# A change to a kernel

A Trainium2 kernel in raw Bass. Each change is traced through the code before it is run; then its result is given, and at the end why.

## The inputs

From the reference program:

~~~python
D_MODEL = 1024
BATCH = 1
SEQ = 256
DEPTH = 1
MLSTM_HEADS = 4
MLSTM_HEAD_DIM = D_MODEL // 8
MLSTM_WIDTH = MLSTM_HEADS * MLSTM_HEAD_DIM
HGRN_HEADS = 4
HGRN_HEAD_DIM = D_MODEL // 8
HGRN_WIDTH = HGRN_HEADS * HGRN_HEAD_DIM
MIX_WIDTH = MLSTM_WIDTH + HGRN_WIDTH
CONV_WIDTH = 4
MLSTM_CHUNK = 64
HGRN_CHUNK = 16
D_FF = ((8 * D_MODEL // 3 + 255) // 256) * 256
FFN_RESIDUAL_WEIGHT = 0.5
EPS = 1e-6
N_MOD = 9
M_NEG = -1e30
PROJ_SPLITS = [MLSTM_WIDTH, MLSTM_WIDTH, MLSTM_WIDTH, MLSTM_WIDTH, 2 * MLSTM_HEADS,
               HGRN_WIDTH, HGRN_WIDTH, HGRN_WIDTH, HGRN_WIDTH]
PROJ_WIDTH = sum(PROJ_SPLITS)
PROJ_IDX = list(np.cumsum(PROJ_SPLITS)[:-1])
CHUNK = 64
Q_BLOCK = 128
FOX_HEADS = 8
FOX_HEAD_DIM = 64
FOX_WIDTH = FOX_HEADS * FOX_HEAD_DIM
RWKV_HEADS = 8
RWKV_HEAD_DIM = 64
RWKV_WIDTH = RWKV_HEADS * RWKV_HEAD_DIM
W_LORA = 64
A_LORA = 64
G_LORA = 128
GN_EPS = 64e-5
PEER_HEADS = 8
PEER_N_KEYS = 128
PEER_N_EXPERTS = PEER_N_KEYS * PEER_N_KEYS
def setup_inputs(seed=0):
    out = dict(first_inputs(seed))
    for name, value in second_inputs(seed + 1).items():
        if name != "x":
            out[name + "_2"] = value
    return out
def setup_inputs(seed=0):
    import zlib
    import numpy as np
    out = dict(_drawn_inputs(seed))
    spreads = {}
    factors = {'ffn1_pre_g': 3.673,
     'ffn1_post_g': 4.79,
     'mix_post_g': 2.893,
     'mlstm_conv_b': 8.0,
     'mlstm_norm_g': 3.788,
     'hgrn_norm_g': 3.726,
     'ffn2_pre_g': 4.123,
     'ffn2_post_g': 5.045,
     'fox_f_bias_2': 35.128,
     'rwkv_w2_2': 8.0,
     'rwkv_k_k_2': 44.794,
     'rwkv_k_a_2': 4.348,
     'rwkv_ln_g_2': 5.377,
     'rwkv_ln_b_2': 45.225,
     'ln1_b_2': 3.945,
     'ln2_b_2': 5.685}
    for name, (base, spread) in spreads.items():
        noise = np.random.default_rng([zlib.crc32(name.encode()), seed]).standard_normal(out[name].shape)
        drawn = base * np.exp(spread * noise) if base else spread * noise
        out[name] = __import__('jax').numpy.asarray(drawn.astype(out[name].dtype))
    for name, factor in factors.items():
        out[name] = (out[name] * factor).astype(out[name].dtype)
    return out
~~~

## The kernel

This version passes the check below. Parts that the changes do not touch are left out, as marked.

~~~python
from contextlib import ExitStack
import concourse.bass as bass
import numpy as np
from concourse import mybir
ALU = mybir.AluOpType
ACT = mybir.ActivationFunctionType
F32 = mybir.dt.float32
F32R = mybir.dt.float32r
FP16 = mybir.dt.float16
U32 = mybir.dt.uint32
AX_X = mybir.AxisListType.X
P = 128
S, D, F = 256, 1024, 2816
TT, KT, FT = S // P, D // P, F // P
N_MOD = 9
# ... lines 16 to 77 left out
    at, where = 0, {}
# ... lines 79 to 82 left out
class Count:
    def __init__(self):
        self.n, self.term = 0, None
    def at(self, n):
        return n if self.term is None else self.term + n
class Banks:
    def __init__(self, banks, done, free):
        self.banks, self.done, self.free = banks, done, free
        self.filled, self.emptied = Count(), Count()
    def take(self, pe):
# ... lines 93 to 95 left out
        return self.banks[(c.n - 1) % 4]
# ... lines 97 to 102 left out
    def get(self, eng):
        c = self.emptied
        eng.wait_ge(self.done, c.at(c.n + 1))
        c.n += 1
        return self.banks[(c.n - 1) % 4]
    def through(self, eng):
        c = self.emptied
        eng.wait_ge(self.free, c.at(c.n + 4))
def loop(eng, total, unroll, body, counts):
    passes = total // unroll
    if passes > 1:
        starts = [c.n for c, _ in counts]
# ... lines 115 to 126 left out
def program(nc, dram, out, where):
    ctx = ExitStack()
    with ctx:
        sems = {}
        stream = dram["stream"]
        def sem(name):
            if name not in sems:
                sems[name] = ctx.enter_context(nc.semaphore(name))
            return sems[name]
        def sb(name, shape, dt=F32):
            return ctx.enter_context(nc.sbuf_tensor(name, shape, dt))
        sizes = {"arena3": FT * S, "arena4": 6 * D, "arena5": 7 * D, "arena1": N_MOD * D, "arena2": 6 * D}
        shared = {"ring": SLOTS * CHUNK, "yT": KT * S, "yb": TT * D, "field": sum(sizes.values()), "tiny": 512}
# ... lines 140 to 142 left out
        ring_flat_r, yT_r, yb_r, arena1_r, arena2_r, arena3_r, arena4_r, arena5_r, tiny_r = [
            rounded[name] for name in ("ring", "yT", "yb", "arena1", "arena2", "arena3", "arena4", "arena5", "tiny")]
        ring_flat, yT_flat, yb, field, tiny = [sb(name, [P, n]) for name, n in shared.items()]
# ... lines 146 to 149 left out
        yb = yb[:, :].rearrange("p (t d) -> p t d", t=TT)
# ... lines 151 to 154 left out
        n_const = max(b for _, b in where["const"].values())
# ... lines 156 to 159 left out
        n_cols = max(b for _, b in where["cols"].values())
# ... lines 161 to 164 left out
        xh = sb("xh", [P, TT, D])
        small = sb("small", [P, 512])
        banks = [ctx.enter_context(nc.psum_tensor(f"bank{i}", [P, 512], F32)) for i in range(8)]
        A = Banks(banks[:4], sem("act_bank_filled"), sem("act_bank_free"))
        V = Banks(banks[4:], sem("dve_bank_filled"), sem("dve_bank_free"))
        mod = arena1[:, :].rearrange("p (m d) -> p m d", m=N_MOD)
# ... lines 171 to 175 left out
        def halves(*places):
            return [arena[:, at:at + HALF] for arena, at in places]
        top_slots = {
            "ffn": [halves((arena4_r, 2048), (arena4_r, 3072)), halves((arena4_r, 4096), (arena4_r, 5120)),
                    halves((arena2_r, 0), (arena2_r, 1024))],
            "mix": [halves((arena5_r, 0), (arena5_r, 1024)), halves((arena5_r, 2048), (arena5_r, 3072)),
                    None, halves((arena2_r, 0), (arena2_r, 1024))],
            "mix2": [halves((arena2_r, 3072), (arena2_r, 4096)), halves((arena2_r, 5120), (arena4_r, 5120))],
# ... lines 184 to 187 left out
            "peer": [halves((arena3_r, 0), (arena3_r, 1024)), halves((arena3_r, 2048), (arena3_r, 3072))]}
        own_at = {"mix": ((arena2, arena2_r, 3072), halves((arena2_r, 5120), (arena5_r, 5632))),
                  "ffn2": ((arena5, arena5_r, 0), top_slots["ffn"][0]),
                  "mix2": ((arena2, arena2_r, 2048), halves((arena2_r, 4096), (arena4_r, 1024))),
                  "peer": ((arena5, arena5_r, 4096), top_slots["peer"][0])}
        def own_chunk(tag):
            (place, place_r, at), tops = own_at[tag]
            return place[:, at:at + CHUNK], place_r[:, at:at + CHUNK], tops
        def top_slot(stage, i):
            if stage in ("w_out", "w_o"):
                return top_slots[stage][i]
            special = {("mix", 15): 3, ("ffn", FT + FT // 2 - 1): 2}
            return top_slots[stage][special.get((stage, i), i % 2)]
        hT_top = arena5_r[:, 0:FT * S].rearrange("p (f s) -> p f s", s=S)
        act_junk = arena4[:, 0:D]
# ... lines 203 to 212 left out
        def v(ins):
            v_steps.n += 1
            ins.then_inc(sem("dve_step"), 1)
            nc.vector.wait_ge(sem("dve_step"), v_steps.at(v_steps.n))
        def a(ins):
            a_steps.n += 1
            ins.then_inc(sem("act_step"), 1)
            nc.scalar.wait_ge(sem("act_step"), a_steps.at(a_steps.n))
        def next_chunk(pe):
            g = chunks.n
            n = 16 * (g // SLOTS + 1)
            pe.wait_ge(landed[g % SLOTS], n if chunks.term is None else chunks.term * (16 // SLOTS) + n)
# ... lines 225 to 237 left out
        def top_chunk_act(act, gap=0):
            g = top_chunks.n
            n = 16 * (g // SLOTS + 1)
            act.wait_ge(landed[g % SLOTS], n if top_chunks.term is None else top_chunks.term * (16 // SLOTS) + n)
# ... lines 242 to 246 left out
        def rest_chunk_dve(dve, parts=range(2)):
# ... lines 248 to 252 left out
            for i in parts:
                top = slot_of("dve")[i]
                half = slice(i * HALF, (i + 1) * HALF)
                done = 2 * c.n - 1 + i
                dve.wait_ge(sem("weight_top_ready"), done if c.term is None else c.term * 2 + done)
# ... lines 258 to 270 left out
        def own_top_act(act, tag):
            whole, _, tops = own_chunk(tag)
            act.wait_ge(sem(f"own_landed_{tag}"), 16)
            for i, top in enumerate(tops):
                nc.scalar.copy(top, whole[:, i * HALF:(i + 1) * HALF]).then_inc(sem(f"own_top_{tag}"), 1)
        def own_rest_pool(pool, tag):
            whole, rest, tops = own_chunk(tag)
            for i, top in enumerate(tops):
                half = slice(i * HALF, (i + 1) * HALF)
                pool.wait_ge(sem(f"own_top_{tag}"), i + 1)
                nc.gpsimd.tensor_tensor(rest[:, half], whole[:, half], top.bitcast(F32), ALU.subtract
                                        ).then_inc(sem(f"own_split_{tag}"), 1)
        def split_dve(top, rest, x):
            v(nc.vector.tensor_copy(top, x))
            return nc.vector.tensor_tensor(rest, x, top.bitcast(F32), ALU.subtract)
        def three_passes(pe, bank, stays, moves, start, stop):
            (s_top, s_rest), (m_top, m_rest) = stays, moves
            first = pe.matmul(bank, s_top, m_top, start=start, stop=False)
            pe.matmul(bank, s_top, m_rest, start=False, stop=False)
            return first, pe.matmul(bank, s_rest, m_top, start=False, stop=stop)
        def root_act(n):
            roots["act"] += 1
            nc.scalar.wait_ge(root_asked, roots["act"])
            nc.scalar.activation(small[:, 64:64 + n], small[:, 0:n], ACT.Sqrt).then_inc(root_done, 1)
        def rstd_dve(dst, ss, n, scale, eps, meanwhile=None):
            roots["dve"] += 1
            nc.vector.tensor_scalar(small[:, 0:n], ss, scale, eps, ALU.mult, ALU.add).then_inc(root_asked, 1)
            if meanwhile is not None:
                meanwhile()
# ... lines 300 to 315 stand in the diff
        def norm_root_act(act, t, ready, value):
            act.wait_ge(ready, value)
            a(nc.scalar.activation(act_junk, xh[:, t, :], ACT.Square, accum_out=small[:, 394 + t:395 + t]))
            nc.scalar.activation(small[:, 396 + t:397 + t], small[:, 394 + t:395 + t], ACT.Sqrt, bias=eps_col,
                                 scale=1.0 / D).then_inc(sem("norm_root"), 1)
        def inverse_root_dve(t):
            norm_roots["dve"] += 1
            nc.vector.wait_ge(sem("norm_root"), norm_roots["dve"])
            v(nc.vector.reciprocal(small[:, 398 + t:399 + t], small[:, 396 + t:397 + t]))
            return small[:, 398 + t:399 + t]
        def scaled_dve(t, sc):
            rstd = inverse_root_dve(t)
            v(nc.vector.scalar_tensor_tensor(yb[:, t, :], xh[:, t, :], rstd, mod[:, sc, :], ALU.mult, ALU.mult))
        def ahead_dve(dve, t, sc, tag):
            dve.wait_ge(sem(f"sum_{tag}"), t + 1)
            nc.vector.tensor_tensor(yb[:, t, :], xh[:, t, :], mod[:, sc, :], ALU.mult)
        def normed_dve(t, sh, tag):
            rstd = inverse_root_dve(t)
            for n in range(2):
# ... lines 335 to 354 stand in the diff
                halves_added["act"] += 1
                act.wait_ge(sem("half_added"), halves_added["act"])
                total = small[:, 400 + 2 * t:402 + 2 * t]
                a(nc.scalar.activation(act_junk[:, 0:512], xh[:, t, n * 512:(n + 1) * 512], ACT.Identity,
                                       accum_out=total[:, n:n + 1]))
                if n == 0:
                    a(nc.scalar.activation(small[:, 404 + t:405 + t], total[:, 0:1], ACT.Identity, scale=-1.0 / D))
                else:
                    less = small[:, 406 + t:407 + t]
                    means["act"] += 1
                    nc.scalar.activation(less, total[:, 1:2], ACT.Identity, bias=small[:, 404 + t:405 + t], scale=-1.0 / D
                                         ).then_inc(sem("mean_known"), 1)
                    act.wait_ge(sem("mean_known"), means["act"])
                    a(nc.scalar.activation(act_junk, xh[:, t, :], ACT.Square, bias=less,
                                           accum_out=small[:, 394 + t:395 + t]))
                    nc.scalar.activation(small[:, 396 + t:397 + t], small[:, 394 + t:395 + t], ACT.Sqrt,
                                         bias=ln_eps_col, scale=1.0 / D).then_inc(sem("norm_root"), 1)
        def layer_sum_dve(dve, t, n, first, need):
            at = slice(n * 512, (n + 1) * 512)
            dve.wait_ge(V.done, first + need[t][n])
            nc.vector.scalar_tensor_tensor(xh[:, t, at], xh[:, t, at], ALPHA, V.banks[(first + 2 * t + n) % 4][:, :],
                                           ALU.mult, ALU.add).then_inc(sem("half_added"), 1)
            halves_added["dve"] += 1
            V.emptied.n += 1
        def centred_dve(dve, t, gain):
            means["dve"] += 1
            dve.wait_ge(sem("mean_known"), means["dve"])
            nc.vector.scalar_tensor_tensor(yb[:, t, :], xh[:, t, :], small[:, 406 + t:407 + t], gain, ALU.add, ALU.mult)
        def layer_out_dve(t, shift, tag):
            rstd = inverse_root_dve(t)
            for n in range(2):
                at = slice(n * 512, (n + 1) * 512)
                nc.vector.scalar_tensor_tensor(xh[:, t, at], yb[:, t, at], rstd, shift[:, at], ALU.mult, ALU.add
                                               ).then_inc(sem(f"y_{tag}"), 1)
        def layer_banks_free_dve(dve):
# ... lines 390 to 415 stand in the diff
            for t in range(TT):
                busy_pe(pe, A, WAITED[tag][t])
                for k in range(0, KT, 4):
                    pe.wait_ge(sem(ready or f"y_{tag}"), 2 * t + k // 4 + 1 if tag in IN_HALVES else t + 1)
                    bank = A.take(pe)
                    for j in range(4):
                        ins = pe.transpose(bank[:, j * P:(j + 1) * P], src[:, t, (k + j) * P:(k + j + 1) * P],
                                           ident)
                    ins.then_inc(A.done, 1)
            if WAITED[tag][2]:
                busy_pe(pe, V, WAITED[tag][2])
        def turn_split_act(act, tokens=range(TT)):
            for t in tokens:
                for k in range(0, KT, 4):
                    bank = A.get(act)
                    nc.scalar.copy(y_top[:, t, k:k + 4, :], bank[:, :].rearrange("p (j s) -> p j s", j=4)
                                   ).then_inc(sem("y_top_ready"), 1)
        turns = Count()
        def turn_split_dve(dve, first_bank, parts=range(2 * TT)):
            for i in parts:
                t, k = i // 2, i % 2 * 4
                turns.n += 1
                dve.wait_ge(sem("y_top_ready"), turns.n)
                bank = A.banks[(first_bank + i) % 4]
                nc.vector.tensor_tensor(y_rest[:, t, k:k + 4, :], bank[:, :].rearrange("p (j s) -> p j s", j=4),
                                        y_top[:, t, k:k + 4, :].bitcast(F32), ALU.subtract).then_inc(A.free, 1)
        def moving_pe(pe, queue, k_tiles=KT, src=None):
            src = yT if src is None else src
# ... lines 444 to 454 left out
        def staying_pe(pe, queue, src=None):
            src = yT if src is None else src
# ... lines 457 to 488 left out
        def own_split_pe(pe, queue, tag):
            turned = turned_at[tag] + 8
            _, rest, tops = own_chunk(tag)
# ... lines 492 to 496 left out
            for j in range(2):
                for k in range(KT):
                    if j == 0 and k == KT // 2:
                        pe.wait_ge(A.free, turned)
                    at = slice(j * P, (j + 1) * P)
                    _, last = three_passes(pe, bank[:, j * S:(j + 1) * S].rearrange("p (t s) -> p t s", t=TT),
# ... lines 503 to 505 left out
        def output_pe(pe, stage, tag):
            chunk_at[stage] = chunks.n
            split_stage("pe", stage)
            four = [V.take(pe) for _ in range(4)]
# ... lines 510 to 539 left out
        BEHIND = {"ffn1": (10, 11), "mix": (16, 17)}
# ... lines 541 to 556 left out
        def first_sum_pe(pe, bank, tile, queue=A):
            pe.matmul(bank[:, :], cst("ones"), partial(tile), start=True, stop=True).then_inc(queue.done, 1)
        def first_turn_pe(pe, bank, i):
            t, k = i % 2, i // 2 * 4
            pe.wait_ge(sem("y_ffn1"), i + 1)
            for j in range(4):
                ins = pe.transpose(bank[:, j * P:(j + 1) * P], yb[:, t, (k + j) * P:(k + j + 1) * P], ident)
# ... lines 564 to 615 left out
        def first_turn_act(act, i):
            t, k = i % 2, i // 2 * 4
            act.wait_ge(V.done, FIRST_TURNS[i] + 1)
            bank = V.banks[FIRST_TURNS[i] % 4]
            nc.scalar.copy(y_top[:, t, k:k + 4, :], bank[:, :].rearrange("p (j s) -> p j s", j=4)
                           ).then_inc(sem("y_top_ready"), 1)
        def ada_act(act):
# ... lines 623 to 627 left out
            for tile in FIRST_ROWS[:2]:
                ada_groups_act(act, tile)
                ada_sum_act(act, tile)
                mark(f"row{tile}", A.free, 4 + A.emptied.n)
# ... lines 632 to 639 left out
        def ada_dve(dve):
# ... lines 641 to 646 left out
            for n, tile in enumerate(FIRST_ROWS[:2]):
                at = slice(n * 512, (n + 1) * 512)
                await_mark(dve, f"row{tile}")
                ins = nc.vector.scalar_tensor_tensor(mod[:, SC1, at], mod[:, SC1, at], 1.0, gains[:, 0, at], ALU.add, ALU.mult)
# ... lines 651 to 653 left out
            for n in range(2):
                bank = V.get(dve)
                at = slice(n * 512, (n + 1) * 512)
                for t in range(TT):
                    ins = nc.vector.scalar_tensor_tensor(yb[:, t, at], bank[:, :], 1.0 / 32, yb[:, t, at], ALU.mult, ALU.add
                                                         ).then_inc(sem("y_ffn1"), 1)
                dve.wait_ge(sem("y_ffn1"), 2 * n + 2)
                nc.vector.memset(small[:, 510:511], 0.0).then_inc(V.free, 1)
# ... lines 662 to 680 left out
        def late_groups_act(act, where):
            A.through(act)
            ada_groups_act(act, BEHIND[where][1])
        def ada_behind_sums_act(act, where):
            for tile in BEHIND[where]:
                ada_sum_act(act, tile)
            mark(f"rows_behind_{where}", A.free, 4 + A.emptied.n)
        def ada_rest_dve(dve):
            await_mark(dve, "hosted_rows")
            dve.wait_ge(sem("gains_in"), 32)
            nc.vector.scalar_tensor_tensor(mod[:, SC2, :], mod[:, SC2, :], 1.0, gains[:, 2, :], ALU.add, ALU.mult)
            nc.vector.scalar_tensor_tensor(mod[:, G1, :], mod[:, G1, :], 0.5, gains[:, 1, :], ALU.mult, ALU.mult
                                           ).then_inc(sem("rows_scaled"), 1)
            dve.wait_ge(sem("rows_scaled"), 1)
        def late_gate_dve(dve, g, weight, gain, where):
            await_mark(dve, f"rows_behind_{where}")
            dve.wait_ge(sem("late_gains_in"), 16)
            v(nc.vector.scalar_tensor_tensor(mod[:, g, :], mod[:, g, :], weight, gains[:, gain, :], ALU.mult, ALU.mult))
# ... lines 699 to 730 left out
        def first_tile_pe(pe, queue):
# ... lines 732 to 735 left out
            for half in range(2):
# ... lines 737 to 742 left out
                for j in range(2):
                    at = slice(j * P, (j + 1) * P)
# ... lines 745 to 751 left out
        def ffn_pe(pe, tag):
# ... lines 753 to 755 left out
            else:
                split_stage_behind_own("pe", "ffn")
                turn_pe(pe, yb, tag)
                ada_groups_pe(pe, BEHIND["mix"][1])
# ... lines 760 to 772 left out
            if tag == "ffn2":
                ada_behind_sums_pe(pe, "mix")
            four = [V.take(pe), V.take(pe)]
            def down_part(w, g, t):
                tokens = slice(t * P, (t + 1) * P)
                for k in range(2):
                    f = 2 * g + k
                    pe.wait_ge(sem(f"hidden_{tag}"), f + 1)
                    for n in range(2):
                        outs = slice(n * 512, (n + 1) * 512)
# ... lines 783 to 820 left out
        def ffn_act(act, tag):
            if tag == "ffn2":
                turn_split_act(act, (1,))
                late_groups_act(act, "mix")
            filled = Count()
            filled.n = V_seen[tag]
            def gate(g, j):
# ... lines 828 to 833 left out
                nc.scalar.activation(sgate[:, (filled.n - 1) % 4, :], V.banks[(filled.n - 1) % 4][:, 0:S],
                                     ACT.Silu).then_inc(sem("gate_ready"), 1)
            if tag == "ffn1":
# ... lines 837 to 845 left out
                for i in range(FT + 1, FT + FT // 2 - 1):
                    top_of_tile_act(act, i)
                    if i - 2 >= FT and i - 2 in SUM_BEHIND:
                        row_sum_act(act, SUM_BEHIND[i - 2])
                        mark("hosted_rows", A.free, 4 + A.emptied.n)
                act.wait_ge(sem("rows_scaled"), 1)
                top_chunk_act(act, 2)
                own_top_act(act, "mix")
                root_table_act()
                bank_root_act(act, V_end[tag], 0, BY_TOKEN)
                norm_root_act(act, 0, sem("sum_mix"), 1)
                bank_root_act(act, V_end[tag], 1, BY_TOKEN)
# ... lines 858 to 861 left out
                tops_behind_own_act("mix", "mix")
            else:
                loop(act, FT, 4, gate, [(filled, 4), (top_chunks, 4), (weight_splits["act"], 4)])
                ada_behind_sums_act(act, "mix")
                for _ in range(FT // 2 - 2):
                    top_chunk_act(act)
                top_chunk_act(act, 2)
                own_top_act(act, "mix2")
                root_table_act()
                bank_root_act(act, V_end[tag], 0, BY_TOKEN)
                bank_root_act(act, V_end[tag], 1, BY_TOKEN)
                tops_behind_own_act("mix2", "mix2")
        mix2_rows = 2 * ADA + FT + FT // 2 + 6 + 10 + 4 + FT + FT // 2
        gates = Count()
        def ffn_dve(dve, tag, sc, sh, g):
            if tag == "ffn2":
                rests_behind_own_dve("ffn", tag)
                turn_split_dve(dve, turned_at[tag], (1, 2, 3))
            def hidden_tile(i, j):
# ... lines 881 to 889 left out
                nc.vector.tensor_tensor(hT[:, i, :], sgate[:, (V.emptied.n - 1) % 4, :], bank[:, S:2 * S], ALU.mult
                                        ).then_inc(V.free, 1)
                V.through(dve)
# ... lines 893 to 898 left out
            else:
                loop(dve, FT, 4, hidden_tile,
                     [(V.emptied, 4), (gates, 4), (rest_chunks, 4), (weight_splits["dve"], 4), (v_steps, 4)])
# ... lines 902 to 909 left out
            if tag == "ffn1":
                residual_dve(dve, 0, g, BY_TOKEN, "mix")
                ahead_dve(dve, 0, SC2, "mix")
                normed_dve(0, SH2, "mix")
                residual_dve(dve, 1, g, BY_TOKEN, "mix")
                ahead_dve(dve, 1, SC2, "mix")
                turn_split_dve(dve, turned_at["mix"], (0,))
                normed_dve(1, SH2, "mix")
                rests_behind_own_dve("mix", "mix")
            else:
                late_gate_dve(dve, G3, 0.5, 5, "mix")
                residual_halves_dve(dve, 0, g, BY_TOKEN, "mix2")
                residual_halves_dve(dve, 1, g, BY_TOKEN, "mix2")
                rests_behind_own_dve("mix2", "mix2")
# ... lines 924 to 949 left out
        head_squares, head_root, head_rstd = [small[:, at:at + 16] for at in (128, 144, 160)]
        level_masks = cst("keep").rearrange("p (l s) -> p l s", s=P)
        gate8 = small[:, 256:272].rearrange("p (t g) -> p t g", t=TT)
        t_ax, t_e, t_l, t_lf, t_b, t_x, t_nm, t_m, t_den, t_em, t_rec = [
            small[:, 272 + 8 * i:280 + 8 * i].rearrange("p (t h) -> p t h", t=TT) for i in range(11)]
# ... lines 955 to 963 left out
        def narrow_pe(pe, n):
            bank = V.take(pe)
            for t in range(TT):
                both = bank[:, 2 * t * n:2 * (t + 1) * n].rearrange("p (x n) -> p x n", x=2)
                for k in range(KT):
                    at = slice(k * n, (k + 1) * n)
# ... lines 970 to 989 left out
        def mix_pe(pe):
            ada_groups_pe(pe, BEHIND["ffn1"][0])
            split_stage_behind_own("pe", "mix")
            turn_pe(pe, yb, "mix")
            ada_groups_pe(pe, BEHIND["ffn1"][1])
            chunk_at["mix"] = chunks.n
            own_split_pe(pe, A, "mix")
# ... lines 997 to 1000 left out
            for _ in range(5):
# ... lines 1002 to 1028 left out
            def decays(i):
                h, t = divmod(i, TT)
                at = slice(h * P, (h + 1) * P)
# ... lines 1032 to 1110 left out
            turn_pe(pe, yb, "mixed")
            output_pe(pe, "w_out", "mixed")
            V_end["mix"] = V.filled.n
            ada_groups_pe(pe, BEHIND["mix"][0])
        def mix_act(act):
# ... lines 1116 to 1119 left out
            for c in range(4):
# ... lines 1121 to 1123 left out
                mark(f"conv_in{c}", A.free, 4 + A.emptied.n)
# ... lines 1125 to 1139 left out
            mark("forget", A.free, 4 + A.emptied.n)
            act.wait_ge(sem("lb_diff"), 1)
            nc.scalar.activation(lb, lb, ACT.Sigmoid).then_inc(sem("lb_ready"), 1)
            for _ in range(4):
# ... lines 1144 to 1163 left out
            mark("mix_gates", A.free, 4 + A.emptied.n)
# ... lines 1165 to 1182 left out
            def decay_exp(i):
# ... lines 1184 to 1187 left out
                mark(f"decay{i}", A.free, 4 + A.emptied.n)
            def head_square(i):
                act.wait_ge(V.done, read_at[i])
                return nc.scalar.activation(square_junk[:, 8 + i, :], V.banks[(read_at[i] - 1) % 4][:, 0:P], ACT.Square,
                                            accum_out=head_squares[:, 8 + i:9 + i])
# ... lines 1193 to 1196 left out
            for i in range(last + 1):
# ... lines 1198 to 1202 left out
                if i == 1:
                    act.wait_ge(V.free, 4 + values_end["m"])
                    for t in range(TT):
                        for h in range(HEADS):
                            ins = nc.scalar.activation(square_junk[:, t * HEADS + h, :], dm[:, h, t * P:(t + 1) * P], ACT.Square,
                                                       accum_out=head_squares[:, t * HEADS + h:t * HEADS + h + 1])
# ... lines 1209 to 1223 left out
                if i - 1 in LOOPED:
                    ada_sum_act(act, LOOPED[i - 1])
                    mark("looped_rows", A.free, 4 + A.emptied.n)
# ... lines 1227 to 1237 left out
            own_top_act(act, "ffn2")
            bank_root_act(act, V_end["mix"], 0, BY_HALF)
            norm_root_act(act, 0, sem("sum_ffn2"), 1)
            bank_root_act(act, V_end["mix"], 1, BY_HALF)
# ... lines 1242 to 1244 left out
            tops_behind_own_act("ffn", "ffn2")
        def mix_pool(pool):
            pool.wait_ge(sem("masks_in"), 16)
            pool.wait_ge(begun, chunk_at["mix"] + 2)
# ... lines 1249 to 1255 left out
            for t in range(TT):
                y, gain = [x[:, t, 0:W1].rearrange("p (h w) -> p h w", w=P) for x in (yb, mixg)]
# ... lines 1258 to 1264 left out
            for t in range(TT):
                y = yb[:, t, W1:W1 + heads * P].rearrange("p (h w) -> p h w", w=P)
                rstd = head_rstd[:, 8:8 + TT * heads].rearrange("p (h t) -> p t h", t=TT)[:, t, :]
                nc.gpsimd.tensor_tensor(y, y, rstd.unsqueeze(2).broadcast_to([P, heads, P]), ALU.mult).then_inc(sem("h_scaled"), 1)
        def mix_dve(dve):
            vec = nc.vector
            turn_split_dve(dve, turned_at["mix"], (1, 2, 3))
            vec.memset(conv_in[:, :, 0:PAD], 0.0).then_inc(sem("conv_pad"), 1)
            narrow_split_dve(col("w_mif"), "mix")
# ... lines 1274 to 1276 left out
            V.through(dve)
# ... lines 1278 to 1298 left out
            for _ in range(2):
# ... lines 1300 to 1302 left out
            V.through(dve)
# ... lines 1304 to 1327 left out
            V.through(dve)
# ... lines 1329 to 1331 left out
            for _ in range(2):
                rest_chunk_dve(dve)
            for what, h in M_SEQ:
# ... lines 1335 to 1352 left out
                if what == "N":
# ... lines 1354 to 1357 left out
                    v(vec.reciprocal(t_rec[:, :, h], t_rec[:, :, h]))
# ... lines 1359 to 1363 left out
            def decay(i):
# ... lines 1365 to 1367 left out
                at = slice(t * P, (t + 1) * P)
# ... lines 1369 to 1375 left out
            def mask(i):
# ... lines 1377 to 1379 left out
                V.through(dve)
# ... lines 1381 to 1384 left out
            def take_out(i):
                h, t = divmod(i, TT)
                at = slice(W1 + h * P, W1 + (h + 1) * P)
                if i == 0:
                    dve.wait_ge(sem("gains_mixed"), 2)
                if i < last - 1:
                    dve.wait_ge(sem("h_squared"), i + 1)
                    bank = V.get(dve)
                    vec.tensor_tensor(yb[:, t, at], bank[:, 0:P], mixg[:, t, at], ALU.mult).then_inc(V.free, 1)
# ... lines 1394 to 1396 left out
                v(vec.reciprocal(rstd, head_root[:, 8 + i:9 + i]))
                bank = V.get(dve)
                vec.scalar_tensor_tensor(yb[:, t, at], bank[:, 0:P], rstd, mixg[:, t, at], ALU.mult, ALU.mult
# ... lines 1400 to 1403 left out
            for i in range(last + 1):
# ... lines 1405 to 1410 left out
                if i == 3:
                    dve.wait_ge(sem("m_roots"), 1)
                    vec.reciprocal(head_rstd[:, 0:8], head_root[:, 0:8]).then_inc(sem("m_rstd"), 1)
                if i == last:
                    V.through(dve)
                    dve.wait_ge(sem("h_roots"), 1)
                    vec.reciprocal(head_rstd[:, 8:8 + last - 1], head_root[:, 8:8 + last - 1]).then_inc(sem("h_rstd"), 1)
# ... lines 1418 to 1422 left out
            for _ in range(3):
# ... lines 1424 to 1426 left out
            v(nc.vector.scalar_tensor_tensor(mod[:, SC3, :], mod[:, SC3, :], 1.0, gains[:, 4, :], ALU.add, ALU.mult))
            residual_dve(dve, 0, G2, BY_HALF, "ffn2")
            ahead_dve(dve, 0, SC3, "ffn2")
            normed_dve(0, SH3, "ffn2")
            residual_dve(dve, 1, G2, BY_HALF, "ffn2")
            ahead_dve(dve, 1, SC3, "ffn2")
            turn_split_dve(dve, turned_at["ffn2"], (0,))
            normed_dve(1, SH3, "ffn2")
# ... lines 1435 to 1469 left out
        PAR = [slice(0, DH), slice(DH, P)]
# ... lines 1471 to 1493 left out
        def fox_exp_act(act, s):
            for h in (s, s + 1):
                act.wait_ge(sem("fox_max"), h + 1)
                for t, a0, b0 in ((0, 0, P), (1, P, 3 * P)):
                    ins = nc.scalar.activation(fdm[:, h, a0:b0], fdm[:, h, a0:b0], ACT.Exp,
                                               bias=f_nm[:, t, h:h + 1], accum_out=f_den[:, t, h:h + 1])
# ... lines 1500 to 1504 left out
        def fox_max_dve(dve, s):
            vec = nc.vector
            for h in (s, s + 1):
# ... lines 1508 to 1510 left out
                V.through(dve)
# ... lines 1512 to 1514 left out
        def fox_probs_dve(dve, s):
            vec = nc.vector
            for h in (s, s + 1):
                dve.wait_ge(sem("fox_exp"), h + 1)
                v(vec.reciprocal(f_rec[:, :, h], f_den[:, :, h]))
# ... lines 1520 to 1540 left out
        def tile_ap(x, m, par):
            n, j = divmod(m, PAIRS // SUB)
            return x[par, SUB * j:SUB * (j + 1), n * CH:(n + 1) * CH] if x is rh else x[par, n, j * DH:(j + 1) * DH]
# ... lines 1544 to 1557 left out
        def group_centre_dve(dve, g):
# ... lines 1559 to 1562 left out
            V.through(dve)
            vec.tensor_tensor(of_group(tmp, g), x, x, ALU.mult).then_inc(sem("group_squares"), 1)
        def group_variance_dve(dve, g):
            bank = V.get(dve)
            nc.vector.tensor_scalar(of_group(tmp, g), wide_bank(bank), 1.0 / DH, GN_EPS, ALU.mult, ALU.add).then_inc(V.free, 1)
            V.through(dve)
            dve.sem_inc(sem("group_variance"), 1)
        def group_scale_dve(dve, g):
            vec, x, root = nc.vector, of_group(yr, g), of_group(tmp, g)
            dve.wait_ge(sem("group_root"), g + 1)
            v(vec.reciprocal(root, root))
# ... lines 1574 to 1627 left out
        def square_pe(pe, g, step, left, right):
            bank = take_as(pe, A, f"square{g}_{step}")
# ... lines 1630 to 1634 left out
        def inverse_pe(pe, g, step):
            wait_emptied(pe, f"square{g}_{step - 1}")
            wait_emptied(pe, f"u{g}" if step == 1 else f"inverse{g}_{step - 1}")
# ... lines 1638 to 1640 left out
            bank = take_as(pe, V, f"inverse{g}_{step}")
# ... lines 1642 to 1664 left out
        def state_pe(pe, n):
# ... lines 1666 to 1669 left out
            for j in range(PAIRS // SUB):
                m, at = c * (PAIRS // SUB) + j, slice(j * P, (j + 1) * P)
# ... lines 1672 to 1754 left out
        def erased_act(act, g):
# ... lines 1756 to 1758 left out
            mark(f"erased{g}", A.free, 4 + A.emptied.n)
        def written_act(act, g):
# ... lines 1761 to 1763 left out
            mark(f"written{g}", A.free, 4 + A.emptied.n)
# ... lines 1765 to 1768 left out
        def read_act(act, n):
            bank = A.get(act)
            nc.scalar.copy(yr[:, :, n * CH:(n + 1) * CH], bank[:, 0:P].rearrange("p (q s) -> p q s", q=PAIRS)).then_inc(A.free, 1)
            mark(f"y_chunks{n // (GRP // SUB)}", A.free, 4 + A.emptied.n)
        def solve_act(act, g):
# ... lines 1774 to 1776 left out
            mark(f"solve{g}", A.free, 4 + A.emptied.n)
# ... lines 1778 to 1807 left out
        def scores_dve(dve, g):
# ... lines 1809 to 1813 left out
            V.through(dve)
# ... lines 1815 to 1818 left out
        def inverse_dve(dve, g, step):
            bank = V.get(dve)
            nc.vector.tensor_tensor(inverse[step % 2], inverse[(step - 1) % 2], quad(bank[:, 0:256]), ALU.add).then_inc(V.free, 1)
            V.through(dve)
# ... lines 1823 to 1876 left out
        def mix2_pe(pe):
            chunk_at["mix2"] = chunks.n
            split_stage_behind_own("pe", "mix2")
            turn_pe(pe, xh, "mix2", "sum_mix2")
            own_split_pe(pe, A, "mix2")
            pe.wait_ge(sem("narrow_mix2"), 1)
            narrow_pe(pe, FOX_H)
            lora_parts = ((PAR[0], wa, 0), (PAR[1], wa, 0), (slice(0, P), gl, 512))
# ... lines 1885 to 1939 left out
            chunk_two = [next_chunk(pe)[:, :].rearrange("p (k n) -> p k n", k=4) for _ in range(2)]
# ... lines 1941 to 1955 left out
            turn_pe(pe, yb, "merged")
            output_pe(pe, "w_o", "merged")
            V_end["mix2"] = V.filled.n
        def mix2_act(act):
# ... lines 1960 to 1962 left out
            for c in range(11):
                bank = A.get(act)
                if c < 7:
                    at = (2 * c - 2) % 14
                    nc.scalar.copy(raw[:, at:at + 2, 1:], two(bank)).then_inc(A.free, 1)
                    mark(f"raw{c}", A.free, 4 + A.emptied.n)
# ... lines 1969 to 1979 left out
                if c in (3, 4):
# ... lines 1981 to 1987 left out
                    mark("decay_and_a", A.free, 4 + A.emptied.n)
# ... lines 1989 to 1992 left out
                if c == 7:
# ... lines 1994 to 1996 left out
                    mark("norms", A.free, 4 + A.emptied.n)
# ... lines 1998 to 2025 left out
            for n in range(2):
                for t in range(TT):
                    at = gates2[:, t, n * D:(n + 1) * D]
                    act.wait_ge(A.free, 4 + A.emptied.n)
# ... lines 2030 to 2037 left out
            for _ in range(3):
                top_chunk_act(act, 4)
            act.dma_start(arena2[:, 0:2 * D], dram["lns"][0:2 * D].partition_broadcast(P)).then_inc(sem("lns_in"), 16)
            own_top_act(act, "peer")
            layer_norm_act(act, [(t, n) for n in range(2) for t in range(TT)])
            tops_behind_own_act("peer", "peer")
        lns = arena2[:, 0:2 * D].rearrange("p (m d) -> p m d", m=2)
        def mix2_dve(dve):
            vec = nc.vector
            turn_split_dve(dve, turned_at["mix2"])
            vec.memset(raw[:, :, 0:1], 0.0)
            narrow_split_dve(col("w_fox"), "mix2")
# ... lines 2050 to 2061 left out
            V.through(dve)
# ... lines 2063 to 2075 left out
            V.through(dve)
# ... lines 2077 to 2096 left out
            V.through(dve)
# ... lines 2098 to 2101 left out
            def inverse_norm(i):
                v(vec.tensor_scalar(half(tmp, i), half(tmp, i), 1e-12, None, ALU.max))
                v(vec.reciprocal(half(tmp, i), half(tmp, i)))
# ... lines 2105 to 2154 left out
            def fox_part(i):
# ... lines 2156 to 2159 left out
                at = slice(n * 512, (n + 1) * 512)
                vec.tensor_tensor(yb[:, t, at], gates2[:, t, at], bank[:, :], ALU.mult).then_inc(V.free, 1)
# ... lines 2162 to 2165 left out
            def merge_dve(n, t):
                bank = V.get(dve)
                at = slice(n * 512, (n + 1) * 512)
                vec.tensor_tensor(part[:, n, :], gates2[:, t, n * 512 + D:(n + 1) * 512 + D], bank[:, :],
                                  ALU.mult).then_inc(V.free, 1)
                V.through(dve)
                return vec.tensor_tensor(yb[:, t, at], yb[:, t, at], part[:, n, :], ALU.add)
# ... lines 2173 to 2188 left out
            turn_split_dve(dve, turned_at["merged"])
            for _ in range(3):
                rest_chunk_dve(dve)
            first = V_end["mix2"] - 4
# ... lines 2193 to 2195 left out
            for t in range(TT):
                layer_sum_dve(dve, t, 1, first, BY_HALF)
                centred_dve(dve, t, lns[:, 0, :])
                layer_out_dve(t, lns[:, 1, :], "peer")
            layer_banks_free_dve(dve)
            rests_behind_own_dve("peer", "peer")
# ... lines 2202 to 2265 left out
        def peer_pe(pe):
            chunk_at["peer"] = chunks.n
            split_stage_behind_own("pe", "peer")
            turn_pe(pe, xh, "peer")
            own_split_pe(pe, A, "peer")
            for _ in range(7):
# ... lines 2272 to 2286 left out
            for t in range(TT):
                for k in range(0, KT, 4):
                    bank = A.take(pe)
                    for j in range(4):
                        ins = pe.transpose(bank[:, j * P:(j + 1) * P], xh[:, t, (k + j) * P:(k + j + 1) * P], ident)
# ... lines 2292 to 2347 left out
            four = [V.take(pe) for _ in range(4)]
            def v_tile(g, j):
# ... lines 2350 to 2355 left out
                for t in range(TT):
                    tokens = slice(t * P, (t + 1) * P)
                    for n in range(2):
                        outs = slice(n * 512, (n + 1) * 512)
# ... lines 2360 to 2388 left out
        def peer_act(act):
# ... lines 2390 to 2397 left out
            def top_expert():
# ... lines 2399 to 2403 left out
                act.wait_ge(expert_landed[n % E_SLOTS], full if tops.term is None else tops.term * (16 // E_SLOTS) + full)
# ... lines 2405 to 2497 left out
        def peer_dve(dve):
# ... lines 2499 to 2506 left out
            vec.memset(small[:, 506:507], 0.0).then_inc(sem("best_ready"), 1)
# ... lines 2508 to 2578 left out
            vec.memset(small[:, 507:508], 0.0).then_inc(sem("all_scaled"), 1)
# ... lines 2580 to 2626 left out
        source += tile_at(LOOPED.values()) + list(range(rest_at + 16, rest_at + 20)) + tile_at(BEHIND["mix"])
# ... lines 2628 to 2636 left out
        def _(sp):
# ... lines 2638 to 2642 left out
            for g in range(SLOTS, len(source)):
# ... lines 2644 to 2647 left out
                if g in row_behind:
# ... lines 2649 to 2651 left out
                    for place, half in zip(row_places[h % 2], (slice(0, HALF), slice(HALF, CHUNK))):
                        sp.dma_start(place, stream[tile_at(HOSTED)[h]][:, half]).then_inc(row_landed[h % 2], 16)
# ... lines 2654 to 2668 left out
            for i in range(2 * TT):
                t, at = i // 2, slice(i % 2 * 512, (i % 2 + 1) * 512)
                sp.wait_ge(sem("y_result"), i + 1)
                sp.dma_start(out.rearrange("b (t p) d -> p (b t) d", p=P)[:, t, at], xh[:, t, at]).then_inc(sem("out_written"), 16)
            sp.wait_ge(sem("out_written"), 16 * 2 * TT)
        @block.tensor
        def _(pe):
# ... lines 2676 to 2682 left out
        def _(act):
            act.dma_start(xh[:, :, :], dram["x"].rearrange("b (t p) d -> p (b t) d", p=P)).then_inc(sem("x_in"), 16)
            act.dma_start(arena2[:, 0:D], dram["gains"][0:D].partition_broadcast(P)).then_inc(sem("first_gain_in"), 16)
            nc.scalar.memzero(small[:, 500:501]).then_inc(A.free, 4)
# ... lines 2687 to 2693 left out
        def _(pool):
# ... lines 2695 to 2704 left out
        def _(dve):
            nc.vector.memset(small[:, 501:502], 0.0).then_inc(V.free, 4)
# ... lines 2707 to 2768 left out
~~~

## The check

Each version is built for the chip and then run in the instruction-level simulator with its race detector on. The run must end, and the outputs must be finite and agree with the reference within bounds. A version can fail by a data race, a semaphore race, a deadlock, NaN or inf, wrong values, a read of memory that it has not written, or a refusal by the build. The simulator fills memory that was never written with NaN and refuses most reads of bytes that still belong to an earlier tile.

## Change 1, to the kernel above

~~~diff
--- before.py
+++ after.py
@@ -300,16 +300,17 @@
             nc.vector.wait_ge(root_done, roots["dve"])
             v(nc.vector.reciprocal(dst, small[:, 64:64 + n]))
         eps_col, ln_eps_col = small[:, 496:497], small[:, 497:498]
-        bank_roots, norm_roots, halves_added = ({"dve": 0, "act": 0} for _ in range(3))
+        squares, bank_roots, norm_roots, halves_added = ({"dve": 0, "act": 0} for _ in range(4))
         BY_TOKEN, BY_HALF = [[1, 2], [3, 4]], [[1, 3], [2, 4]]
         def root_table_act():
             nc.scalar.activation(small[:, 502:503], eps_col, ACT.Sqrt)
         def bank_root_act(act, end, t, need):
             for n in range(2):
                 act.wait_ge(V.done, end - 4 + need[t][n])
-                ins = nc.scalar.activation(act_junk[:, n * 512:(n + 1) * 512], V.banks[(end - 4 + 2 * t + n) % 4][:, :], ACT.Square,
-                                           accum_out=small[:, 384 + 2 * t + n:385 + 2 * t + n])
-            a(ins)
+                nc.scalar.activation(act_junk[:, n * 512:(n + 1) * 512], V.banks[(end - 4 + 2 * t + n) % 4][:, :], ACT.Square,
+                                     accum_out=small[:, 384 + 2 * t + n:385 + 2 * t + n]).then_inc(sem("bank_squared"), 1)
+            squares["act"] += 2
+            act.wait_ge(sem("bank_squared"), squares["act"])
             a(nc.scalar.activation(small[:, 380 + t:381 + t], small[:, 384 + 2 * t:385 + 2 * t], ACT.Identity, bias=eps_col, scale=1.0 / D))
             nc.scalar.activation(small[:, 388 + t:389 + t], small[:, 385 + 2 * t:386 + 2 * t], ACT.Sqrt, bias=small[:, 380 + t:381 + t],
                                  scale=1.0 / D).then_inc(sem("bank_root"), 1)
@@ -335,20 +336,35 @@
                 at = slice(n * 512, (n + 1) * 512)
                 nc.vector.scalar_tensor_tensor(yb[:, t, at], yb[:, t, at], rstd, mod[:, sh, at], ALU.mult, ALU.add
                                                ).then_inc(sem(f"y_{tag}"), 1)
-        def residual_dve(dve, t, g, need, tag):
+        def gated_places(t, first, need):
+            if need is BY_TOKEN:
+                return [yb[:, t, 0:512], yb[:, t, 512:1024]]
+            return [V.banks[(first + 2 * t + n) % 4][:, :] for n in range(2)]
+        def gated_banks_dve(dve, t, g, need):
+            first = V.emptied.n - 2 * t
+            places = gated_places(t, first, need)
+            for n in range(2):
+                dve.wait_ge(V.done, first + need[t][n])
+                squares["dve"] += 1
+                dve.wait_ge(sem("bank_squared"), squares["dve"])
+                V.emptied.n += 1
+                ins = nc.vector.tensor_tensor(places[n], V.banks[(first + 2 * t + n) % 4][:, :],
+                                              mod[:, g, n * 512:(n + 1) * 512], ALU.mult)
+            v(ins)
             bank_roots["dve"] += 1
             dve.wait_ge(sem("bank_root"), bank_roots["dve"])
             v(nc.vector.reciprocal(small[:, 392 + t:393 + t], small[:, 388 + t:389 + t]))
-            first = V.emptied.n - 2 * t
-            for n in range(2):
-                at = slice(n * 512, (n + 1) * 512)
-                dve.wait_ge(V.done, first + need[t][n])
-                V.emptied.n += 1
-                nc.vector.scalar_tensor_tensor(yb[:, t, at], V.banks[(first + 2 * t + n) % 4][:, :],
-                                               small[:, 392 + t:393 + t], mod[:, g, at], ALU.mult, ALU.mult
-                                               ).then_inc(V.free, 1)
+            return places
+        def gated_half_dve(t, n, place):
+            at = slice(n * 512, (n + 1) * 512)
+            return nc.vector.scalar_tensor_tensor(xh[:, t, at], place, small[:, 392 + t:393 + t], xh[:, t, at],
+                                                  ALU.mult, ALU.add)
+        def residual_dve(dve, t, g, need, tag):
+            places = gated_banks_dve(dve, t, g, need)
+            gated_half_dve(t, 0, places[0])
+            gated_half_dve(t, 1, places[1]).then_inc(sem(f"sum_{tag}"), 1)
+            nc.vector.memset(small[:, 508:509], 0.0).then_inc(V.free, 2)
             V.through(dve)
-            nc.vector.tensor_tensor(xh[:, t, :], xh[:, t, :], yb[:, t, :], ALU.add).then_inc(sem(f"sum_{tag}"), 1)
         means = {"dve": 0, "act": 0}
         def layer_norm_act(act, order):
             for t, n in order:
@@ -390,26 +406,17 @@
             dve.wait_ge(sem("half_added"), halves_added["dve"])
             nc.vector.memset(small[:, 511:512], 0.0).then_inc(V.free, 4)
         def residual_halves_dve(dve, t, g, need, tag):
-            bank_roots["dve"] += 1
-            dve.wait_ge(sem("bank_root"), bank_roots["dve"])
-            v(nc.vector.reciprocal(small[:, 392 + t:393 + t], small[:, 388 + t:389 + t]))
-            first = V.emptied.n - 2 * t
+            places = gated_banks_dve(dve, t, g, need)
             for n in range(2):
-                at = slice(n * 512, (n + 1) * 512)
-                dve.wait_ge(V.done, first + need[t][n])
-                V.emptied.n += 1
-                nc.vector.scalar_tensor_tensor(yb[:, t, at], V.banks[(first + 2 * t + n) % 4][:, :],
-                                               small[:, 392 + t:393 + t], mod[:, g, at], ALU.mult, ALU.mult
-                                               ).then_inc(V.free, 1)
-                V.through(dve)
-                nc.vector.tensor_tensor(xh[:, t, at], xh[:, t, at], yb[:, t, at], ALU.add).then_inc(sem(f"sum_{tag}"), 1)
+                gated_half_dve(t, n, places[n]).then_inc(sem(f"sum_{tag}"), 1)
+            nc.vector.memset(small[:, 509:510], 0.0).then_inc(V.free, 2)
         def busy_pe(pe, queue, n):
             c = queue.filled
             pe.wait_ge(queue.free, c.at(c.n + 1))
             for _ in range(n):
                 pe.matmul(queue.banks[c.n % 4][:, 0:P], ident, ident, start=True, stop=True)
         IN_HALVES = ("mix", "ffn2", "mix2", "peer")
-        WAITED = {"mix": (0, 16, 0), "ffn2": (0, 14, 0), "mix2": (0, 6, 5), "merged": (0, 0, 3), "peer": (0, 13, 4),
+        WAITED = {"mix": (0, 11, 0), "ffn2": (0, 8, 0), "mix2": (0, 4, 5), "merged": (0, 0, 3), "peer": (0, 13, 4),
                   "mixed": (0, 0, 0)}
         def turn_pe(pe, src, tag, ready=None):
             turned_at[tag] = A.filled.n
~~~

### Trace

1. Hunks in order.
 - Counters: a fourth dict, `squares`, is added.
 - `bank_root_act`: both Squares now carry `.then_inc(sem("bank_squared"), 1)`, and `a(ins)` becomes a wait on that semaphore.
 - `gated_places` and `gated_banks_dve` are new: bank times gate row, into yb (BY_TOKEN) or back into the same V bank (BY_HALF).
 - `gated_half_dve` is new: xh = place * rstd + xh.
 - `residual_dve` now increments `sum_{tag}` on the second half, and V.free by 2 on a memset of small column 508.
 - `residual_halves_dve` does the same with one sum increment per half and column 509; its `V.through` is gone.
 - `WAITED`: 16, 14, 6 become 11, 8, 4.

2. ACT side: are the accumulators complete before they are read? For t=0 the Squares write small 384 and 385, the semaphore reaches 2, and `squares["act"] += 2` makes the wait 2. The next Identity reads 384 and the Sqrt reads 385. For t=1 the columns are 386 and 387 and the wait is 4. The third stage pair gives 6 and 8, and so on. Only ACT increments this semaphore, one per Square, so a full count means every Square has finished. The removed `a(ins)` took its count in `a_steps` with it, since `a` raises `a_steps.n` itself. Closed by `act.wait_ge(sem("bank_squared"), squares["act"])`.

3. DVE side: can DVE touch a bank that ACT is still reading? ACT order is (t0,n0), (t0,n1), (t1,n0), (t1,n1), and DVE asks for 1, 2, 3, 4 in the same order. In ffn1, DVE waits for 1 and reads bank (first+0)%4 while ACT may be squaring bank (first+1)%4. These are different banks, and the Trainium skill's PSUM page says different banks do not collide. At count 2, bank first+1 is also released by ACT. `first = V.emptied.n - 2 * t` is evaluated before the increments: with emptied = E, t=0 gives E and leaves E+2; t=1 gives E+2-2 = E. Banks are E..E+3, matching ACT's `end - 4 + 2 * t + n`. Every printed residual stage calls both sides for t=0 and t=1, so the counts stay paired.

4. BY_HALF, PE against the in-place write. `need` is [[1,3],[2,4]]: bank (0,0) is touched after done E+1, (0,1) after E+3. PE may still be writing (1,1) in its own bank. The waits on `V.done` stand in front of each access, so the bank being rewritten is finished. Later PE use needs V.free, taken up in step 7.

5. Operand legality. `tensor_tensor(places[n], V.banks[...], mod[...])` has one PSUM input and one SBUF input, with an F32 output in PSUM. `gated_half_dve` in BY_HALF reads place from PSUM, the scalar from SBUF and xh from SBUF: one PSUM tensor input. In BY_TOKEN yb and xh are both SBUF, starting at partition 0, so the same quadrant. Shapes are [P,512] throughout. In-place F32 into PSUM is a 4-byte write. A DVE write does not change the written bits, and the matmuls in `busy_pe`, which later go into these banks, use start=True. No refusal here.

6. Same-engine read after write. Does `gated_half_dve` read places before they land? `v(ins)` waits on the second multiply; the first was issued ahead of it on the strict FIFO DVE queue, whose next op starts only when the pipe has emptied, so its writes precede the second's completion. Then `v(nc.vector.reciprocal(...))` is waited for before the scalar column 392+t is used. `need is BY_TOKEN` compares the very list object the callers pass, so ffn1 and ffn2 take yb and mix takes the banks.

7. V.free. Can it rise before the halves have read their banks? The memset carrying `then_inc(V.free, 2)` has no wait in front of it, whereas `layer_banks_free_dve` puts a wait before its memset. In BY_HALF the two halves read PSUM and PE may overwrite on that count. The memset is behind them in a strict FIFO, and the vector page says the next op does not start until the pipe empties (an output hazard), so the reads are over when the memset completes. What that page warns about is a later DVE op reading fresh data without a semaphore; here nothing reads data the memset depends on. In BY_TOKEN and for `residual_halves_dve` the banks were already drained by the multiplies that `v(ins)` waited for, so only the mix stage leans on the FIFO. Total: 2 per t, matching two `V.emptied.n += 1`, so `V.through` asks for E+2+4 and gets it.

8. `sum_{tag}`. residual_dve increments once per t on the second half; `norm_root_act(act, 0, sem("sum_mix"), 1)` reads all of xh[:,0,:], first half included. The first half is ahead of the second in the same FIFO, so one completion covers both. `ahead_dve` waits t+1 before reading xh and overwriting yb; in BY_TOKEN the halves, which read yb, are finished by then. For mix2, `turn_pe(pe, xh, "mix2", "sum_mix2")` waits 2t + k//4 + 1: 1, 2, 3, 4, and the halves increment in exactly that order.

9. The `V.through` lost in residual_halves. It guarded a yb write then read, now guarded by `v(ins)`. Before `layer_sum_dve` next reads xh on DVE many waited ops intervene. Closed.

10. Is yb free earlier? The multiply now precedes bank_root. PE's transposes of yb for that ffn, and its gate and up matmuls, which read the same bytes as `y_top`, lie ahead of the matmuls whose V.done is waited on, so no PE reader remains. The G1 gate was waited for by rows_scaled and G3 by `late_gate_dve`'s `v`. The G2 scaling sits in left-out lines; it is now needed one short chain earlier but on the same DVE queue.

11. Deadlock. ACT in ffn1: roots for t=0, then a wait for sum_mix 1, then roots for t=1. DVE residual 0 needs squares 1 and 2 and bank_root 1, all before ACT's wait; residual 1 needs 3 and 4 after it. V.free still follows bank_root, as before. No cycle.

12. `WAITED` only changes how many dummy matmuls go into a bank that `busy_pe` found free, start and stop both True. Columns 508 and 509 collide with no printed column; other uses may lie in left-out lines. One more semaphore is taken; the total cannot be formed.

13. Weighing: no fault found. The riskiest new access is PE reusing a V bank after the mix stage while `gated_half_dve` reads it, closed by `nc.vector.memset(small[:, 508:509], 0.0).then_inc(V.free, 2)` behind it in the FIFO. Values are the same product regrouped. The forecast is a pass, with a race on that count as the remaining risk.

Verdict before the run: it passes the check (chance of passing: 82 in 100).

### Result

The version passed the check. It also gave the right result on a Trainium2 chip.

## Why change 1 passed

A near version failed with a data race:

~~~text
PsumBankConflict: PSUM bank conflict (core 0): Activation READ(bank4) and the earlier DVE READ(bank4) both use PSUM bank 4, partitions 0-31, and nothing orders them: the earlier instruction is DVE instruction #211 and engine Activation is only synchronized with DVE instructions through #210.
Prior Instruction I-13554 : DVE TensorTensor wait:S[dve_bank_filled]>=29 out=[dt.float32@yb_set:[[2048, 128], [1, 512]]] in=[dt.float32@bank4_set:[[512, 128], [1, 512]], dt.float32@field_set+20992:[[34304, 128], [1, 512]]] op=AluOpType.mult 
[cut]
~~~

From that version to this one (the hunks that bear on the fault; one other is left out):

~~~diff
--- before.py
+++ after.py
@@ -301,5 +301,5 @@
             v(nc.vector.reciprocal(dst, small[:, 64:64 + n]))
         eps_col, ln_eps_col = small[:, 496:497], small[:, 497:498]
-        bank_roots, norm_roots, halves_added = ({"dve": 0, "act": 0} for _ in range(3))
+        squares, bank_roots, norm_roots, halves_added = ({"dve": 0, "act": 0} for _ in range(4))
         BY_TOKEN, BY_HALF = [[1, 2], [3, 4]], [[1, 3], [2, 4]]
         def root_table_act():
@@ -308,7 +308,8 @@
             for n in range(2):
                 act.wait_ge(V.done, end - 4 + need[t][n])
-                ins = nc.scalar.activation(act_junk[:, n * 512:(n + 1) * 512], V.banks[(end - 4 + 2 * t + n) % 4][:, :], ACT.Square,
-                                           accum_out=small[:, 384 + 2 * t + n:385 + 2 * t + n])
-            a(ins)
+                nc.scalar.activation(act_junk[:, n * 512:(n + 1) * 512], V.banks[(end - 4 + 2 * t + n) % 4][:, :], ACT.Square,
+                                     accum_out=small[:, 384 + 2 * t + n:385 + 2 * t + n]).then_inc(sem("bank_squared"), 1)
+            squares["act"] += 2
+            act.wait_ge(sem("bank_squared"), squares["act"])
             a(nc.scalar.activation(small[:, 380 + t:381 + t], small[:, 384 + 2 * t:385 + 2 * t], ACT.Identity, bias=eps_col, scale=1.0 / D))
             nc.scalar.activation(small[:, 388 + t:389 + t], small[:, 385 + 2 * t:386 + 2 * t], ACT.Sqrt, bias=small[:, 380 + t:381 + t],
@@ -336,23 +337,32 @@
                 nc.vector.scalar_tensor_tensor(yb[:, t, at], yb[:, t, at], rstd, mod[:, sh, at], ALU.mult, ALU.add
                                                ).then_inc(sem(f"y_{tag}"), 1)
+        def gated_places(t, first, need):
+            if need is BY_TOKEN:
+                return [yb[:, t, 0:512], yb[:, t, 512:1024]]
+            return [V.banks[(first + 2 * t + n) % 4][:, :] for n in range(2)]
         def gated_banks_dve(dve, t, g, need):
             first = V.emptied.n - 2 * t
+            places = gated_places(t, first, need)
             for n in range(2):
-                at = slice(n * 512, (n + 1) * 512)
                 dve.wait_ge(V.done, first + need[t][n])
+                squares["dve"] += 1
+                dve.wait_ge(sem("bank_squared"), squares["dve"])
                 V.emptied.n += 1
-                ins = nc.vector.tensor_tensor(yb[:, t, at], V.banks[(first + 2 * t + n) % 4][:, :], mod[:, g, at], ALU.mult)
+                ins = nc.vector.tensor_tensor(places[n], V.banks[(first + 2 * t + n) % 4][:, :],
+                                              mod[:, g, n * 512:(n + 1) * 512], ALU.mult)
             v(ins)
             bank_roots["dve"] += 1
             dve.wait_ge(sem("bank_root"), bank_roots["dve"])
             v(nc.vector.reciprocal(small[:, 392 + t:393 + t], small[:, 388 + t:389 + t]))
-        def gated_half_dve(t, n):
+            return places
+        def gated_half_dve(t, n, place):
             at = slice(n * 512, (n + 1) * 512)
-            return nc.vector.scalar_tensor_tensor(xh[:, t, at], yb[:, t, at], small[:, 392 + t:393 + t], xh[:, t, at],
+            return nc.vector.scalar_tensor_tensor(xh[:, t, at], place, small[:, 392 + t:393 + t], xh[:, t, at],
                                                   ALU.mult, ALU.add)
         def residual_dve(dve, t, g, need, tag):
-            gated_banks_dve(dve, t, g, need)
-            gated_half_dve(t, 0).then_inc(V.free, 2)
-            gated_half_dve(t, 1).then_inc(sem(f"sum_{tag}"), 1)
+            places = gated_banks_dve(dve, t, g, need)
+            gated_half_dve(t, 0, places[0])
+            gated_half_dve(t, 1, places[1]).then_inc(sem(f"sum_{tag}"), 1)
+            nc.vector.memset(small[:, 508:509], 0.0).then_inc(V.free, 2)
             V.through(dve)
         means = {"dve": 0, "act": 0}
~~~

The likeliest break is one V bank under two engines. ACT squares it in `bank_root_act` while DVE now multiplies the same bank early in `gated_banks_dve`, no longer behind `bank_root`. The line that keeps them apart is `dve.wait_ge(sem("bank_squared"), squares["dve"])`, fed by `.then_inc(sem("bank_squared"), 1)` on each Square. ACT and DVE walk the four banks in the same order, so count k, which runs on from stage to stage, means that the k-th Square has completed.

The near version lacked both lines: DVE's multiply waited only for `V.done` (`S[dve_bank_filled]>=29`), as ACT's Square did. The message names a DVE TensorTensor reading bank4 into yb and an Activation READ of bank4, with nothing ordering them. The Activation is likely the Square. Two reads suffice: the PSUM page says two engines on one bank and quadrant collide, reads against reads included.

In the kernel before the change the DVE read stood behind `dve.wait_ge(sem("bank_root"), bank_roots["dve"])`, which follows both Squares.

In the mix stage the product goes back into the bank, so V.free must rise after the halves have read it. The memset with `.then_inc(V.free, 2)` stands behind them on the in-order DVE queue.

The trace in hindsight. The forecast was right. Step 3 decided it: it matched the `bank_squared` counts 1 to 4 to banks E to E+3 on both engines. Step 2 slips in one count: 6 and 8 belong to the second stage, not the third, whose counts are 10 and 12. Steps 6 and 7 state the drain too broadly, since a next DVE op that is not held starts before the pipe has emptied. On step 7's doubt, that the halves may still read PSUM when the memset raises V.free, the checker reported no race and the chip run gave right values; the reason itself rests on the in-order DVE queue, because by the Vector page's model this memset is not held and the drain does not keep it back. Step 13 ranks that count as the riskiest access, whereas the near version broke at the ACT against DVE read that step 3 closes. Step 10 for the G2 scaling and step 12 for other uses of the small columns rested on left-out lines; the pass leaves no fault showing there.

To carry over. When a read of a PSUM bank is moved ahead of the wait that used to cover another engine's read of that bank, look for a per-bank semaphore between the two engines. Two reads of one bank and quadrant already conflict.
